# A change to a kernel

A Trainium2 kernel in Tile for eight cores. Each change is traced through the code before it is run; then its result is given, and at the end why.

## The inputs

From the reference program:

~~~python
D_MODEL = 1024
BATCH = 1
SEQ = 256
DEPTH = 1
N_HEADS_ATTN = 8
HEAD_DIM = 64
ROPE_DIM = HEAD_DIM // 4
ROPE_THETA = 500000.0
N_HEADS_IDX = 8
IDX_DIM = 64
TOPK_MAX = 256
Q_BLOCK = 128
N_POOL_GROUPS = 4
POOL_GROUP_DIM = 64
POOL_WINDOWS = (2, 4, 8, 16)
N_MEM = 256
N_HEADS_MEM = 4
N_BRANCHES = 3
N_EXPERTS = 32
TOP_K = 4
D_EXPERT = D_MODEL
SWIGLU_ALPHA = 1.702
SWIGLU_LIMIT = 7.0
MOE_BLOCK = 128
EPS = 1e-6
ATTN_W = N_HEADS_ATTN * HEAD_DIM
POOL_W = N_POOL_GROUPS * POOL_GROUP_DIM
MEM_W = N_HEADS_MEM * HEAD_DIM
IDXQ_W = N_HEADS_IDX * IDX_DIM
IN_SPLITS = (ATTN_W, ATTN_W, ATTN_W, IDXQ_W, IDX_DIM, N_HEADS_IDX, POOL_W, MEM_W)
IN_W = sum(IN_SPLITS)
kernel_name = "hybrid_dsa_pool_memory_moe_block"
_drawn_inputs = setup_float32
def setup_float32(seed: int = 0) -> dict:
    key = jax.random.key(0)
    ks = jax.random.split(key, 24)
    f32 = jnp.float32
    L = DEPTH
    def nrm(k, shape, fan_in):
        return jax.random.normal(k, shape, f32) * (fan_in ** -0.5)
    def gain(k, shape):
        return 1.0 + 0.05 * jax.random.normal(k, shape, f32)
    def bias(k, shape, s=0.02):
        return s * jax.random.normal(k, shape, f32)
    return {
        "x": jax.random.normal(ks[0], (BATCH, SEQ, D_MODEL), f32),
        "mem": jax.random.normal(ks[1], (BATCH, N_MEM, D_MODEL), f32),
        "norm_mix_g": gain(ks[2], (L, D_MODEL)),
        "w_in": nrm(ks[3], (L, D_MODEL, IN_W), D_MODEL),
        "w_gate": nrm(ks[4], (L, D_MODEL, N_BRANCHES * D_MODEL), D_MODEL),
        "b_gate": bias(ks[5], (L, N_BRANCHES * D_MODEL)),
        "w_proj_attn": nrm(ks[6], (L, ATTN_W, D_MODEL), ATTN_W),
        "w_proj_pool": nrm(ks[7], (L, POOL_W, D_MODEL), POOL_W),
        "w_proj_mem": nrm(ks[8], (L, MEM_W, D_MODEL), MEM_W),
        "pool_w_group": nrm(ks[9], (L, N_POOL_GROUPS, POOL_GROUP_DIM, POOL_GROUP_DIM), POOL_GROUP_DIM),
        "pool_scale": gain(ks[10], (L, POOL_W)),
        "mem_norm_g": gain(ks[11], (L, D_MODEL)),
        "w_mem_kv": nrm(ks[12], (L, D_MODEL, 2 * MEM_W), D_MODEL),
        "w_out": nrm(ks[13], (L, D_MODEL, D_MODEL), D_MODEL),
        "norm_ffn_g": gain(ks[14], (L, D_MODEL)),
        "w_router": nrm(ks[15], (L, D_MODEL, N_EXPERTS), D_MODEL),
        "b_router": bias(ks[16], (L, N_EXPERTS), 0.01),
        "w_up": nrm(ks[17], (L, N_EXPERTS, D_MODEL, 2 * D_EXPERT), D_MODEL),
        "b_up": bias(ks[18], (L, N_EXPERTS, 2 * D_EXPERT)),
        "w_down": nrm(ks[19], (L, N_EXPERTS, D_EXPERT, D_MODEL), D_EXPERT),
        "b_down": bias(ks[20], (L, N_EXPERTS, D_MODEL)),
        "norm_final_g": gain(ks[21], (D_MODEL,)),
    }
def setup_float32(seed=0):
    import zlib
    import numpy as np
    out = dict(_drawn_inputs(seed))
    spreads = {}
    factors = {'b_gate': 3.714, 'mem_norm_g': 3.436, 'b_up': 5.587, 'b_down': 6.378}
    for name, (base, spread) in spreads.items():
        noise = np.random.default_rng([zlib.crc32(name.encode()), seed]).standard_normal(out[name].shape)
        drawn = base * np.exp(spread * noise) if base else spread * noise
        out[name] = __import__('jax').numpy.asarray(drawn.astype(out[name].dtype))
    for name, factor in factors.items():
        out[name] = (out[name] * factor).astype(out[name].dtype)
    return out
def setup_inputs():
    return {k: jnp.asarray(v).astype(jnp.bfloat16) for k, v in setup_float32(0).items()}
~~~

## The kernel

This version passes the check below.

~~~python
from contextlib import ExitStack
import numpy as np
import concourse.bass as bass
import concourse.tile as tile
from concourse import mybir
BF = mybir.dt.bfloat16
HF = mybir.dt.float16
F32 = mybir.dt.float32
ACT = mybir.ActivationFunctionType
OP = mybir.AluOpType
AX = mybir.AxisListType
C8 = ("core_a", "core_b", "hbm")
RG = [list(range(8))]
EPS = 1e-6
CAP = 64
DEPTH = 4
NBUF = 33
ALIAS = {
    "gS0": "raw", "th0": "tk", "lt0": "cneg", "gS1": "m0", "th1": "m1", "lt1": "m2",
    "gSo": "smpT", "tho": "sapT", "lto": "Bw", "aT0": "smp", "aT1": "sap", "ysb0": "yb0", "ysb1": "yb1",
    "GT": "junk", "P": "mba", "G": "gt",
}
def input_shard_spec():
    return {
        "w_proj_attn": (None, None, C8),
        "w_proj_pool": (None, None, C8),
        "w_proj_mem": (None, None, C8),
        "w_out": (None, C8, None),
        "w_up": (None, C8, None, None),
        "b_up": (None, C8, None),
        "w_down": (None, C8, None, None),
        "b_down": (None, C8, None),
    }
TAU = np.array([32 * S + 16 * b + i for b in range(2) for S in range(8) for i in range(16)])
def _rope_consts():
    ang = TAU[None, :] * (500000.0 ** (-np.arange(8) / 8.0))[:, None]
    out = np.zeros((16, 2, 256))
    out[0:8, 0], out[8:16, 0] = np.cos(ang), np.cos(ang)
    out[0:8, 1], out[8:16, 1] = np.sin(ang), np.sin(ang)
    return out.astype(np.float16)
def _pool_consts():
    out = np.zeros((4, 128, 512))
    s, t = TAU[:, None], TAU[None, :]
    for g, w in enumerate((2, 4, 8, 16)):
        lo = np.maximum(t + 1 - w, 0)
        B = ((s >= lo) & (s <= t)) / (t + 1 - lo) - (s == t)
        out[g] = np.concatenate([B[0:128], B[128:256]], 1)
    return out.astype(np.float16)
def _causal_consts():
    own = np.arange(256).reshape(8, 32)
    return (np.arange(256)[None, None, :] > own[:, :, None]).astype(np.float16)
KI, KR, KSEL, KM, KB, KG, KW = 0, 128, 256, 320, 448, 456, 472
def _shared_consts():
    K = np.zeros((128, KW))
    p = np.arange(128)
    K[:, KI : KI + 128] = np.eye(128)
    for h in (0, 64):
        for m in range(8):
            K[h + m + 8, KR + h + m] = -1.0
            K[h + m, KR + h + m + 8] = 1.0
    for b in range(2):
        for i in range(16):
            K[p % 16 == i, KSEL + b * 32 + b * 16 + i] = 1.0
    K[:, KM : KM + 128] = (p[:, None] % 32) == (p[None, :] % 32)
    for r in (0, 32):
        for k in range(8):
            K[r + k, KB + k] = 1.0
            K[r + 8, KB + k] = k >= 4
    for j in range(8):
        K[32 * (j // 4) + j % 4, KG + j] = 1.0
        K[32 * (j // 4) + 4 + j % 4, KG + 8 + j] = 1.0
        K[8, KG + 8 + j] = 1.0
    return K.astype(np.float16)
def kernel(tc, ins, outs):
    nc = tc.nc
    kk_d = nc.inline_tensor(_shared_consts(), name="shared_consts")
    rope_d = nc.inline_tensor(_rope_consts(), name="rope_consts")
    pool_d = nc.inline_tensor(_pool_consts(), name="pool_consts")
    caus_d = nc.inline_tensor(_causal_consts(), name="causal_consts")
    pid = nc.sync.partition_id()
    gpid = nc.gpsimd.partition_id()
    grp = pid // 2
    sb = tc.alloc_tile_pool(name="sb", bufs=1)
    wp = tc.alloc_tile_pool(name="wp", bufs=NBUF)
    ps = tc.alloc_tile_pool(name="ps", bufs=1, space=bass.MemoryType.PSUM)
    def T(shape, dt, name, tag=None):
        tag = tag or name
        return sb.tile(shape, dt, name=name, tag=ALIAS.get(tag, tag))
    def Wu(shape, name, dt=BF):
        return wp.tile(shape, dt, name=name, tag="w")
    def dep(d, prev, why):
        tc.add_manual_dep(d.ins, prev.ins.name, mybir.DependencyInfo(mybir.DependencyClass.Sync, mybir.DependencyReason.DATA), reason=why)
    turn = [0]
    def PM(shape, name, dt=F32, tag=None):
        if tag is None:
            tag = "m%d" % (turn[0] % 6)
            turn[0] += 1
        return ps.tile(shape, dt, name=name, tag=tag, bufs=1)
    def PT(shape, name, dt=HF):
        return ps.tile(shape, dt, name=name, tag="t", bufs=2)
    ld = nc.sync.dma_start
    mm = nc.tensor.matmul
    def heat(ps, n):
        for _ in range(n):
            mm(ps, lhsT=warm[:, 0:128], rhs=warm[:], start=True, stop=True)
    ET = mybir.EngineType
    order = ExitStack()
    order.enter_context(tc.manual_schedule(engines={ET.PE, ET.DVE, ET.Activation, ET.Pool}))
    ldg = nc.gpsimd.dma_start
    act = nc.scalar.activation
    vec = nc.vector
    xsb = Wu([128, 2, 1024], "xsb")
    xv = ins["x"][0].rearrange("(S b i) d -> b S i d", S=8, b=2)
    ld(out=xsb[:, 0, :], in_=xv[0])
    nc.scalar.dma_start(out=xsb[:, 1, :], in_=xv[1])
    kk = T([128, KW], HF, "kk")
    nc.scalar.dma_start(out=kk[:], in_=kk_d[:, :])
    gmem = T([128, 256], BF, "gmem")
    nc.scalar.dma_start(out=gmem[:], in_=ins["mem_norm_g"][0].rearrange("(q f) -> q f", q=4).unsqueeze(1).to_broadcast([4, 32, 256]))
    ident = kk[:, KI : KI + 128]
    wi = ins["w_in"][0].rearrange("(p c) f -> p c f", c=8)
    wAB = Wu([128, 2, 8, 128], "wAB")
    wA, wB = wAB[:, 0], wAB[:, 1]
    ld(out=wA[:, :, 64:128], in_=wi[:, :, bass.ds(pid * 64 + 1536, 64)])
    ld(out=wA[:, :, 0:64], in_=wi[:, :, bass.ds(pid * 64, 64)])
    ld(out=wB[:, :, 64:128], in_=wi[:, :, 2048:2112])
    ld(out=wB[:, :, 0:64], in_=wi[:, :, bass.ds(pid * 64 + 512, 64)])
    hist = []
    def paced(out, in_, depth, after=None):
        d = ld(out=out, in_=in_)
        if len(hist) >= depth:
            dep(d, hist[-depth], "pace")
        if after is not None:
            dep(d, after, "scratch first")
        hist.append(d)
    wVu = Wu([128, 2048], "wVu")
    wV = wVu[:, 0:1032].rearrange("p (c f) -> p c f", c=8)
    wmk = wVu[:, 1032:1544].rearrange("p (c f) -> p c f", c=8)
    wmv = wVu[:, 1544:1800].rearrange("p (c f) -> p c f", c=8)
    wG1 = Wu([128, 2, 8, 128], "wG1")
    wG2 = Wu([128, 2048], "wG2")
    wg = [wG1[:, 0], wG1[:, 1], wG2[:, 0:1024].rearrange("p (c f) -> p c f", c=8)]
    wQ = wG2[:, 1024:1536].rearrange("p (c f) -> p c f", c=8)
    Bw = T([128, 512], HF, "Bw")
    wkv = ins["w_mem_kv"][0].rearrange("(c p) f -> p c f", p=128)
    wgv = ins["w_gate"][0].rearrange("(p c) f -> p c f", c=8)
    paced(wV[:, :, 0:64], wi[:, :, bass.ds(pid * 64 + 1024, 64)], 4)
    paced(wQ, wi[:, :, bass.ds(grp * 64 + 2376, 64)], 4)
    paced(wmk, wkv[:, :, bass.ds(grp * 64, 64)], 4)
    paced(wmv, wkv[:, :, bass.ds(pid * 32 + 256, 32)], 4)
    paced(wV[:, :, 64:128], wi[:, :, bass.ds(grp * 64 + 2120, 64)], 4)
    paced(Bw[:], pool_d[bass.ds(grp, 1)].rearrange("o p w -> p (o w)"), 4)
    for k in range(3):
        for c in (0, 4):
            paced(wg[k][:, c : c + 4], wgv[:, c : c + 4, bass.ds(pid * 128 + 1024 * k, 128)], 4)
    wOu = Wu([128, 2048], "wOu")
    wpp = wOu[:, 0:512].rearrange("p (r f) -> p r f", r=4)
    wpa = wOu[:, 512:1024].rearrange("p (r f) -> p r f", r=4)
    wo = wOu[:, 1024:2048]
    paced(wpp[0:64], ins["w_proj_pool"][0].rearrange("(p r) f -> p r f", r=4), 4)
    paced(wpp[64:128], ins["w_proj_mem"][0].rearrange("(p r) f -> p r f", r=4), 4)
    paced(wpa, ins["w_proj_attn"][0].rearrange("(p r) f -> p r f", r=4), 4)
    paced(wo, ins["w_out"][0], 4)
    xxn = Wu([128, 2, 1024], "xxn", HF)
    xT = Wu([128, 8, 256], "xT", HF)
    mTa = Wu([128, 8, 256], "mTa", HF)
    wus, wds = [[] for _ in range(4)], [{} for _ in range(4)]
    tail = []
    def unit(e, u, after=None):
        wuv = ins["w_up"][0, e].rearrange("(c p) f -> p c f", p=128)
        wdv = ins["w_down"][0, e].rearrange("(c p) f -> p c f", p=128)
        whole = e == 3 or (e == 2 and u >= 6)
        if u < 8:
            w = Wu([128, 2048], "wu")
            cuts = [(w[:], wuv[:, u, :])] if whole else [(w[:, 1024 * k : 1024 * k + 1024], wuv[:, u, 1024 * k : 1024 * k + 1024]) for k in range(2)]
            wus[e].append(w)
        elif e < 3:
            c = 2 * (u - 8)
            w = Wu([128, 2, 1024], "wd")
            cuts = [(w[:], wdv[:, c : c + 2, :])] if whole else [(w[:, k, :], wdv[:, c + k, :]) for k in range(2)]
            for k in range(2):
                for f in range(2):
                    wds[e][c + k, f] = w[:, k, f * 512 : f * 512 + 512]
        else:
            f, c = (u - 8) // 2, 4 * ((u - 8) % 2)
            w = Wu([128, 4, 512], "wd")
            if f == 0:
                cuts = [(w[:, k : k + 2, :], wdv[:, c + k : c + k + 2, 0:512]) for k in (0, 2)]
            else:
                cuts = [(w[:, :, o : o + 256], wdv[:, c : c + 4, 512 + o : 768 + o]) for o in (0, 256)]
                tail.append(cuts)
                cuts = [] if c == 0 else [tail[0][0], tail[1][0], tail[0][1], tail[1][1]]
            for k in range(4):
                wds[e][c + k, f] = w[:, k, :]
        for o, i in cuts:
            paced(o, i, 4 if e == 3 and u >= 8 else 3 if len(cuts) == 1 else 4, after)
    for u in range(12):
        unit(0, u)
    mhalf = T([128, 2], F32, "mhalf")
    nc.gpsimd.memset(mhalf[:], -0.5)
    lims = T([128, 2], F32, "lims")
    nc.gpsimd.memset(lims[:, 0:1], 7.0)
    nc.gpsimd.memset(lims[:, 1:2], 0.851 * 7.0)
    wj = T([128, 1], F32, "wj")
    nc.gpsimd.memset(wj[:], 0.0)
    act(wj[:], wj[:], ACT.Tanh)
    gmix = T([128, 8], BF, "gmix")
    ldg(out=gmix[:], in_=ins["norm_mix_g"][0].rearrange("(p c) -> p c", c=8))
    cs = T([128, 2, 256], HF, "cs")
    warm = T([128, 512], BF, "warm")
    vec.memset(warm[:], 0.0)
    vec.memset(cs[:, 0, :], 1.0)
    vec.memset(cs[:, 1, :], 0.0)
    ones = T([128, 256], HF, "ones")
    vec.memset(ones[:], 1.0)
    mo = T([128, 256], BF, "mo")
    ldg(out=mo[:], in_=ins["mem"][0, bass.ds(gpid * 32, 32), :].rearrange("t (q f) -> q t f", q=4))
    with nc.allow_non_contiguous_dma(reason="a column per core"):
        ldg(out=wV[:, :, 128:129], in_=wi[:, :, bass.ds(gpid + 2112, 1)])
    for o in (0, 64):
        ldg(out=cs[o : o + 16], in_=rope_d[:, :, :])
    pw = PM([128, 512], "pw")
    for _ in range(12):
        mm(pw[:], lhsT=warm[:, 0:128], rhs=warm[:], start=True, stop=True)
    junk = T([128, 1024], BF, "junk")
    junk2 = T([128, 1024], BF, "junk2", "B1")
    gmx = T([128, 8], F32, "gmx")
    nbig = T([128, 128], BF, "nbig")
    mfq = T([128, 128], F32, "mfq")
    def rstd(eng, ss, name):
        ms = T([128, 1], F32, name + "ms")
        rs = T([128, 1], F32, name + "rs")
        eng.tensor_scalar(ms[:], ss[:], 1.0 / 1024, EPS, op0=OP.mult, op1=OP.add)
        nc.gpsimd.tensor_tensor(rs[:], ms[:], mhalf[:, 0:1], op=OP.pow)
        return rs
    def transposed(xn, b):
        pt = PT([128, 8, 128], "pt")
        xv = xn[:, b, :].rearrange("p (a c) -> p c a", c=8)
        for c in range(8):
            nc.tensor.transpose(pt[:, c, :], xv[:, c, :], ident)
        return pt
    xss = [T([128, 1], F32, "xss%d" % b) for b in range(2)]
    vec.scalar_tensor_tensor(junk2[:], xsb[:, 0, :], 1.0, xsb[:, 0, :], op0=OP.mult, op1=OP.mult, accum_out=xss[0][:])
    act(junk[:], xsb[:, 1, :], ACT.Square, accum_out=xss[1][:])
    xrs = [rstd(vec, xss[b], "x%d" % b) for b in range(2)]
    vec.tensor_copy(gmx[:], gmix[:])
    vec.tensor_copy(mfq[:], kk[:, KM : KM + 128])
    mss = T([128, 1], F32, "mss")
    act(T([128, 256], BF, "msq", "mkb")[:], mo[:], ACT.Square, accum_out=mss[:])
    for b in range(2):
        vec.tensor_scalar_mul(xxn[:, b, :], xsb[:, b, :], xrs[b][:])
    def scale_cols(b):
        vec.tensor_tensor(xT[:, 0:5, b * 128 : b * 128 + 128], pts[b][:, 0:5, :], gmix[:, 0:5].unsqueeze(2).to_broadcast([128, 5, 128]), op=OP.mult)
        for c in range(5, 8):
            nc.scalar.mul(xT[:, c, b * 128 : b * 128 + 128], pts[b][:, c, :], gmx[:, c : c + 1])
    pts = [transposed(xxn, 0)]
    scale_cols(0)
    psNm = PM([128, 1], "psNm")
    mm(psNm[:], lhsT=mfq[:], rhs=mss[:], start=True, stop=True)
    pts.append(transposed(xxn, 1))
    mrs = rstd(vec, psNm, "m")
    scale_cols(1)
    mxn = T([128, 256], HF, "mxn")
    vec.scalar_tensor_tensor(mxn[:], mo[:], mrs[:], gmem[:], op0=OP.mult, op1=OP.mult)
    scr = T([128, 2, 256], HF, "scr")
    mba = T([128, 2, 256], BF, "mba")
    yMA = T([128, 8, 256], HF, "yMA", "B3")
    yPM, yA = yMA[:, 0:4, :], yMA[:, 4:8, :]
    hr = T([128, 2, 1024], HF, "hr", "B2")
    xall = T([128, 8, 256], HF, "xall")
    gl = T([128, 2, 4], F32, "gl")
    dsts = [scr[:], yPM[0:64], mba[:], yPM[64:128], yA, hr[:, 0, :], hr[:, 1, :], xall[:], gl[:], mTa[:]]
    X_S, X_P, X_B, X_M, X_A, X_H0, X_H1, X_X, X_G, X_K = range(10)
    first = ExitStack()
    cc = first.enter_context(tc.collective(replica_groups=RG, shared_outs=dsts, sems=10))
    def put(k, src, view=None, **kw):
        cc.remote_dma_broadcast_einops(dsts[k] if view is None else view, src, remote_sem=cc.sems[k], **kw)
    def take(k):
        cc.wait_inc(cc.sems[k], 16, acquire=[dsts[k]])
    psA = [PM([128, 256], "psA%d" % g) for g in range(2)]
    for g, w in enumerate((wA, wB)):
        if g == 1:
            ptm = PT([128, 2, 128], "ptm")
            for k in range(2):
                nc.tensor.transpose(ptm[:, k, :], mxn[:, k * 128 : k * 128 + 128], ident)
            mown = T([128, 256], HF, "mown")
            m_own = vec.tensor_copy(mown[:].rearrange("p (k f) -> p k f", k=2), ptm[:])
            put(X_K, mown[:], repeat="R p (a i) -> S p a R i", sizes={"i": 32}, view=mTa[:].rearrange("p a (R i) -> p a R i", R=8))
            for e in range(1, 4):
                for u in range(12):
                    unit(e, u, m_own if (e, u) == (1, 0) else None)
        for c in range(8):
            mm(psA[g][:], lhsT=w[:, c, :], rhs=xT[:, c, :], start=c == 0, stop=c == 7)
    with nc.allow_non_contiguous_dma(reason="a column per core, 32 values"):
        c01 = T([32, 256], HF, "c01")
        ldg(out=c01[:], in_=caus_d[bass.ds(gpid, 1)].rearrange("o p w -> p (o w)"))
        pwg = T([64, 32], BF, "pwg")
        ldg(out=pwg[:], in_=ins["pool_w_group"][0].rearrange("g c (h f) -> h g c f", h=2)[bass.ds(gpid % 2, 1), bass.ds(gpid // 2, 1)].rearrange("a b c f -> c (a b f)"))
        psc = T([32, 1], BF, "psc")
        ldg(out=psc[:], in_=ins["pool_scale"][0, bass.ds(gpid * 32, 32)].unsqueeze(1))
        bg = T([1, 3, 128], BF, "bg")
        ldg(out=bg[:], in_=ins["b_gate"].rearrange("o (k f) -> o k f", k=3)[:, :, bass.ds(gpid * 128, 128)])
    pscf = T([32, 1], F32, "pscf")
    nc.gpsimd.tensor_copy(pscf[:], psc[:])
    raw = T([128, 2, 256], HF, "raw")
    psR = [PM([128, 256], "psR%d" % g) for g in range(2)]
    t1 = T([128, 2, 256], F32, "t1")
    t2 = T([128, 2, 256], F32, "t2")
    qiq = T([128, 256], HF, "qiq")
    kik = T([128, 256], HF, "kik")
    for g, o in enumerate((qiq, kik)):
        nc.scalar.copy(raw[:, g, :], psA[g][:])
        mm(psR[g][:], lhsT=kk[:, KR : KR + 128], rhs=raw[:, g, :], start=True, stop=True)
        vec.tensor_tensor(t2[:, g, :], psA[g][:], cs[:, 0, :], op=OP.mult)
        vec.tensor_tensor(t1[:, g, :], psR[g][:], cs[:, 1, :], op=OP.mult)
        vec.tensor_tensor(o[:], t1[:, g, :], t2[:, g, :], op=OP.add)
    psV = PM([128, 2, 129], "psV")
    for b in range(2):
        for c in range(8):
            mm(psV[:, b, :], lhsT=xT[:, c, b * 128 : b * 128 + 128], rhs=wV[:, c, :], start=c == 0, stop=c == 7)
    iwf = T([128, 2], F32, "iwf")
    vec.tensor_copy(iwf[:], psV[:, :, 128])
    psS = PM([128, 2, 256], "psS")
    for b in range(2):
        mm(psS[:, b, :], lhsT=qiq[64:128, b * 128 : b * 128 + 128], rhs=kik[64:128, :].rearrange("p (b S i) -> p S b i", b=2, S=8), start=True, stop=True)
    scp = T([128, 2, 256], HF, "scp")
    for b in range(2):
        vec.tensor_scalar(scp[:, b, :], psS[:, b, :], 0.0, iwf[:, b : b + 1], op0=OP.max, op1=OP.mult)
    take(X_K)
    put(X_S, scp[:], rearrange="R (S i) b s -> S (R i) b s", sizes={"i": 16})
    vu = T([128, 2, 128], HF, "vu")
    nc.scalar.copy(vu[:], psV[:, :, 0:128])
    psQ = PM([64, 256], "psQ")
    for c in range(8):
        mm(psQ[:], lhsT=wQ[:, c, :], rhs=xT[:, c, :], start=c == 0, stop=c == 7)
    qm = T([64, 256], HF, "qm")
    nc.scalar.copy(qm[:], psQ[:])
    psP = PM([64, 256], "psP")
    for b in range(2):
        mm(psP[:], lhsT=vu[:, b, 64:128], rhs=Bw[:, 256 * b : 256 * b + 256], start=b == 0, stop=b == 1)
    pld = T([64, 256], HF, "pld")
    nc.scalar.copy(pld[:], psP[:])
    psK = PM([64, 256], "psK")
    for a in range(8):
        mm(psK[:], lhsT=wmk[:, 2 * (a % 4) + a // 4, :], rhs=mTa[:, a, :], start=a == 0, stop=a == 7)
    km = T([64, 256], HF, "km")
    nc.scalar.copy(km[:], psK[:])
    psVm = PM([128, 2, 32], "psVm")
    for b in range(2):
        for a in range(8):
            mm(psVm[:, b, :], lhsT=mTa[:, a, b * 128 : b * 128 + 128], rhs=wmv[:, 2 * (a % 4) + a // 4, :], start=a == 0, stop=a == 7)
    psLm = PM([128, 2, 256], "psLm")
    for b in range(2):
        mm(psLm[:, b, :], lhsT=qm[:, b * 128 : b * 128 + 128], rhs=km[:], start=True, stop=True)
    vm = T([128, 2, 32], HF, "vm")
    nc.scalar.copy(vm[:], psVm[:])
    psM = PM([32, 256], "psM")
    mm(psM[:], lhsT=pwg[:], rhs=pld[:], start=True, stop=True)
    yp = T([32, 256], HF, "yp")
    nc.scalar.mul(yp[:], psM[:], pscf[:])
    take(X_S)
    put(X_P, yp[:], repeat="R (a r) f -> S (R a) r f", sizes={"r": 4})
    gt = T([128, 3, 256], HF, "gt")
    def gate(k):
        psG = PM([128, 256], "psG")
        mm(psG[:], lhsT=bg[0:1, k, :], rhs=ones[0:1, :], start=True, stop=False)
        for c in range(8):
            mm(psG[:], lhsT=wg[k][:, c, :], rhs=xT[:, c, :], start=False, stop=c == 7)
        act(gt[:, k, :], psG[:], ACT.Tanh, scale=0.5)
    cneg = T([32, 256], F32, "cneg")
    vec.tensor_scalar(cneg[:], c01[:], -1e30, None, op0=OP.mult)
    vec.tensor_scalar(nbig[:], ident, -1e30, None, op0=OP.mult)
    def softmax_a(psL, name):
        mx = T([128, 2], F32, name + "mx")
        vec.reduce_max(mx[:], psL[:], axis=AX.X)
        nm = T([128, 2], F32, name + "nm")
        vec.tensor_scalar(nm[:], mx[:], -0.125, None, op0=OP.mult)
        p = T([128, 2, 256], HF, name + "p")
        sm = T([128, 2], F32, name + "sm")
        for b in range(2):
            act(p[:, b, :], psL[:, b, :], ACT.Exp, bias=nm[:, b : b + 1], scale=0.125, accum_out=sm[:, b : b + 1])
        return p, sm
    def softmax_b(p, sm, name):
        ri = T([128, 2], F32, name + "ri")
        vec.reciprocal(ri[:], sm[:])
        for b in range(2):
            vec.tensor_scalar_mul(p[:, b, :], p[:, b, :], ri[:, b : b + 1])
        pt = PT([128, 2, 256], "ptp")
        for b in range(2):
            for s in range(2):
                nc.tensor.transpose(pt[:, s, b * 128 : b * 128 + 128], p[:, b, s * 128 : s * 128 + 128], ident)
        return pt
    pm, smm = softmax_a(psLm, "sm")
    psT = PM([32, 256], "psT")
    for b in range(2):
        mm(psT[:], lhsT=kk[:, KSEL + 32 * b : KSEL + 32 * b + 32], rhs=scr[:, b, :], start=b == 0, stop=b == 1)
    tk = T([32, 256], F32, "tk")
    vec.tensor_tensor(tk[:], psT[:], cneg[:], op=OP.add)
    m8 = T([32, 8], F32, "m8")
    for k in range(8):
        vec.max(m8[:], tk[:])
        vec.match_replace(tk[:], m8[:], tk[:], -3e38)
        if k == 1:
            ptm = softmax_b(pm, smm, "sm")
            pTm = T([128, 2, 256], HF, "smpT")
            nc.scalar.copy(pTm[:], ptm[:])
            psYm = PM([32, 256], "psYm")
            gate(0)
            for c in range(2):
                mm(psYm[:], lhsT=vm[:, c, :], rhs=pTm[:, c, :], start=c == 0, stop=c == 1)
            ym = T([32, 256], HF, "ym")
            nc.scalar.copy(ym[:], psYm[:])
            gate(1)
            gate(2)
    mkb = T([32, 256], BF, "mkb")
    tv = tk[:].rearrange("p (S b i) -> p S b i", b=2, S=8)
    cv = c01[:].rearrange("p (S b i) -> p S b i", b=2, S=8)
    for b in range(2):
        vec.scalar_tensor_tensor(mkb[:, 128 * b : 128 * b + 128].rearrange("p (S i) -> p S i", S=8), tv[:, :, b, :], -2e38, cv[:, :, b, :], op0=OP.is_gt, op1=OP.max)
    xo = T([128, 256], BF, "xo")
    g2 = T([128, 256], BF, "g2")
    gf = T([128, 256], BF, "gf")
    wr = T([128, 8, 32], BF, "wr")
    br = T([1, 32], BF, "br")
    bu = T([41, 4, 128], BF, "bu")
    nc.gpsimd.memset(bu[:], 1.0)
    bd = T([4, 1024], BF, "bd")
    put(X_M, ym[:], repeat="R (a r) f -> S (R a) r f", sizes={"r": 4})
    take(X_P)
    ldg(out=xo[:], in_=ins["x"][0, bass.ds(gpid * 32, 32), :].rearrange("t (q f) -> q t f", q=4))
    ldg(out=g2[:], in_=ins["norm_ffn_g"][0].rearrange("(q f) -> q f", q=4).unsqueeze(1).to_broadcast([4, 32, 256]))
    ldg(out=wr[:], in_=ins["w_router"][0].rearrange("(c p) e -> p c e", p=128))
    ldg(out=br[:], in_=ins["b_router"][:, :])
    take(X_M)
    put(X_B, mkb[:], repeat="R (b i) s -> S (R i) b s", sizes={"i": 16})
    ldg(out=bd[:], in_=ins["b_down"][0])
    buv = ins["b_up"][0].rearrange("e (g h k p) -> h g k e p", g=2, h=2, k=4)
    for hb in range(2):
        for g in range(2):
            ldg(out=bu[32 * hb + 4 * g : 32 * hb + 4 * g + 4], in_=buv[hb, g])
    psL = PM([128, 2, 256], "psL")
    take(X_B)
    for b in range(2):
        mm(psL[:, b, :], lhsT=qiq[0:64, b * 128 : b * 128 + 128], rhs=kik[0:64, :], start=True, stop=False)
        mm(psL[:, b, :], lhsT=nbig[:], rhs=mba[:, b, :], start=False, stop=True)
    psPP = [PM([128, 256], "psPP%d" % k) for k in range(2)]
    for k in range(2):
        for r in range(4):
            mm(psPP[k][:], lhsT=wpp[64 * k : 64 * k + 64, r, :], rhs=yPM[64 * k : 64 * k + 64, r, :], start=r == 0, stop=r == 3)
    m1 = T([128, 256], F32, "m1")
    m2 = T([128, 256], F32, "m2")
    m0 = T([128, 256], F32, "m0")
    vec.scalar_tensor_tensor(m1[:], gt[:, 1, :], 1.0, psPP[0][:], op0=OP.add, op1=OP.mult)
    vec.scalar_tensor_tensor(m2[:], gt[:, 2, :], 1.0, psPP[1][:], op0=OP.add, op1=OP.mult)
    vec.tensor_tensor(m1[:], m1[:], m2[:], op=OP.add)
    pa, sma = softmax_a(psL, "sa")
    pta = softmax_b(pa, sma, "sa")
    pTa = T([128, 2, 256], HF, "sapT")
    vec.tensor_copy(pTa[:, 0, :], pta[:, 0, :])
    nc.scalar.copy(pTa[:, 1, :], pta[:, 1, :])
    psY = PM([64, 256], "psY")
    for s in range(2):
        mm(psY[:], lhsT=vu[:, s, 0:64], rhs=pTa[:, s, :], start=s == 0, stop=s == 1)
    ya = T([64, 256], HF, "ya")
    vec.tensor_copy(ya[:], psY[:])
    put(X_A, ya[:], repeat="R (a r) f -> S (R a) r f", sizes={"r": 4})
    iot = T([128, 256], HF, "iot")
    U = T([128, 128], HF, "U")
    nc.gpsimd.iota(iot[:], pattern=[[1, 256]], base=0, channel_multiplier=0, allow_small_or_imprecise_dtypes=True)
    nc.gpsimd.affine_select(out=U[:], in_=ones[:, 0:128], compare_op=OP.is_gt, fill=0.0, base=0, pattern=[[1, 128]], channel_multiplier=-1)
    take(X_A)
    psPA = PM([128, 256], "psPA")
    for r in range(4):
        mm(psPA[:], lhsT=wpa[:, r, :], rhs=yA[:, r, :], start=r == 0, stop=r == 3)
    mg = T([128, 256], HF, "mg")
    for b in range(2):
        o = slice(128 * b, 128 * b + 128)
        vec.scalar_tensor_tensor(m0[:, o], gt[:, 0, o], 1.0, psPA[:, o], op0=OP.add, op1=OP.mult)
        vec.tensor_tensor(mg[:, o], m0[:, o], m1[:, o], op=OP.add)
    hp = T([128, 2, 1024], HF, "hp", "B1")
    for b in range(2):
        psH = [PM([128, 512], "psH") for f in range(2)]
        for f in range(2):
            mm(psH[f][:], lhsT=mg[:, b * 128 : b * 128 + 128], rhs=wo[:, f * 512 : f * 512 + 512], start=True, stop=True)
        nc.scalar.mul(hp[:, b, 0:512], psH[0][:], 0.5)
        vec.tensor_scalar_mul(hp[:, b, 512:1024], psH[1][:], 0.5)
        put(X_H0 + b, hp[:, b, :], rearrange="R (S i) f -> S (R i) f", sizes={"i": 16})
    take(X_H0)
    take(X_H1)
    def fold(ps, r, qs=(0, 1, 2, 3)):
        for q in qs:
            for b in range(2):
                mm(ps[32 * q : 32 * q + 32, :], lhsT=kk[:, KSEL + 32 * b : KSEL + 32 * b + 32], rhs=r[:, b, 256 * q : 256 * q + 256], start=b == 0, stop=b == 1)
    def row_rstd(h, PSP, name):
        ss = T([128, 1], F32, name + "ss")
        act(T([128, 256], BF, name + "sq", "mkb")[:], h[:], ACT.Square, accum_out=ss[:])
        psN = PSP([128, 1], name + "psN")
        mm(psN[:], lhsT=mfq[:], rhs=ss[:], start=True, stop=True)
        ms = T([128, 1], F32, name + "ms")
        vec.tensor_scalar(ms[:], psN[:], 1.0 / 1024, EPS, op0=OP.mult, op1=OP.add)
        rs = T([128, 1], F32, name + "rs")
        nc.gpsimd.tensor_tensor(rs[:], ms[:], mhalf[:, 0:1], op=OP.pow)
        return rs
    psHs = PM([128, 256], "psHs")
    fold(psHs, hr)
    h = T([128, 256], F32, "h")
    vec.tensor_tensor(h[:], psHs[:], xo[:], op=OP.add)
    rs2 = row_rstd(h, PM, "n2")
    psLg = PM([32, 32], "psLg")
    mm(psLg[:], lhsT=ones[0:1, 0:32], rhs=br[:], start=True, stop=False)
    xn2 = T([128, 256], HF, "xn2")
    vec.scalar_tensor_tensor(xn2[:], h[:], rs2[:], g2[:], op0=OP.mult, op1=OP.mult)
    put(X_X, xn2[:], repeat="R (q i) f -> S (R i) q f", sizes={"i": 16})
    ptx = PT([128, 2, 128], "ptx")
    for k in range(2):
        nc.tensor.transpose(ptx[:, k, :], xn2[:, k * 128 : k * 128 + 128], ident)
    xT2 = T([128, 2, 128], HF, "xT2")
    vec.tensor_copy(xT2[:], ptx[:])
    for q in range(4):
        for k in range(2):
            mm(psLg[:], lhsT=xT2[:, k, 32 * q : 32 * q + 32], rhs=wr[:, 2 * q + k, :], start=False, stop=(q == 3 and k == 1))
    pw = PM([128, 512], "pw2")
    for _ in range(10):
        mm(pw[:], lhsT=warm[:, 0:128], rhs=warm[:], start=True, stop=True)
    lg = T([32, 32], F32, "lg")
    vec.tensor_copy(lg[:], psLg[:])
    t8 = T([32, 8], F32, "t8")
    vec.max(t8[:], lg[:])
    nv = T([32, 1], F32, "nv")
    vec.tensor_scalar(nv[:], t8[:, 0:1], -1.0, None, op0=OP.mult)
    ex = T([32, 32], F32, "ex")
    act(ex[:], lg[:], ACT.Exp, bias=nv[:])
    gm = T([32, 32], F32, "gm")
    gs = T([32, 1], F32, "gs")
    vec.scalar_tensor_tensor(gm[:], lg[:], t8[:, 3:4], ex[:], op0=OP.is_ge, op1=OP.mult, accum_out=gs[:])
    gi = T([32, 1], F32, "gi")
    vec.reciprocal(gi[:], gs[:])
    gts = T([32, 32], F32, "gts")
    vec.tensor_scalar_mul(gts[:], gm[:], gi[:])
    put(X_G, gts[:], rearrange="R (b i) (S e) -> S (R i) b e", sizes={"i": 16})
    take(X_X)
    take(X_G)
    first.close()
    ldg(out=gf[:], in_=ins["norm_final_g"].rearrange("(q f) -> q f", q=4).unsqueeze(1).to_broadcast([4, 32, 256]))
    glb = T([128, 2, 4], HF, "glb")
    vec.tensor_copy(glb[:], gl[:])
    mk = T([128, 2, 4], HF, "mk")
    vec.tensor_scalar(mk[:], gl[:], 0.0, None, op0=OP.is_gt)
    psPos = PM([128, 2, 4], "psPos")
    mm(psPos[:, 0, :], lhsT=U[:], rhs=mk[:, 0, :], start=True, stop=True)
    mm(psPos[:, 1, :], lhsT=ones[:, 0:128], rhs=mk[:, 0, :], start=True, stop=False)
    mm(psPos[:, 1, :], lhsT=U[:], rhs=mk[:, 1, :], start=False, stop=True)
    pos = T([128, 2, 4], F32, "pos")
    vec.tensor_scalar(pos[:], mk[:], -1000.0, 1000.0, op0=OP.mult, op1=OP.add)
    vec.tensor_tensor(pos[:], pos[:], psPos[:], op=OP.add)
    P = T([128, 8, CAP], HF, "P")
    G = T([128, 8, CAP], HF, "G")
    posv = pos[:].rearrange("p b e -> p (b e)").unsqueeze(2).to_broadcast([128, 8, CAP])
    glv = gl[:].rearrange("p b e -> p (b e)").unsqueeze(2).to_broadcast([128, 8, CAP])
    vec.tensor_tensor(P[:], iot[:, 0:CAP].unsqueeze(1).to_broadcast([128, 8, CAP]), posv, op=OP.is_equal)
    vec.tensor_tensor(G[:], P[:], glv, op=OP.mult)
    psC = PM([128, 4], "psC")
    for b in range(2):
        mm(psC[:], lhsT=ones[:, 0:128], rhs=mk[:, b, :], start=b == 0, stop=b == 1)
    GT = T([128, 4, 256], HF, "GT")
    gT4 = T([4, 2, 128], HF, "gT4")
    accs = []
    def init_gates():
        pt4 = PT([4, 2, 128], "pt4")
        for b in range(2):
            nc.tensor.transpose(pt4[:, b, :], glb[:, b, :], ident)
        nc.scalar.copy(gT4[:], pt4[:])
    def init_scatter():
        for e2 in range(2):
            ptg = PT([128, 2, 256], "ptg")
            for k in range(2):
                for b in range(2):
                    for o in (0, 64):
                        nc.tensor.transpose(ptg[o : o + 64, k, b * 128 : b * 128 + 128], G[:, 4 * b + 2 * e2 + k, :], ident)
            nc.scalar.mul(GT[:, 2 * e2 : 2 * e2 + 2, :], ptg[:], -0.5)
    def init_sums():
        for b in range(2):
            accs.append([PM([128, 512], "acc%d%d" % (b, f), tag="m%d" % (2 * b + f)) for f in range(2)])
            for f in range(2):
                mm(accs[b][f][:], lhsT=gT4[:, b, :], rhs=bd[:, f * 512 : f * 512 + 512], start=True, stop=False)
    init_gates()
    for _ in range(2):
        mm(pw[:], lhsT=warm[:, 0:128], rhs=warm[:], start=True, stop=True)
    init_sums()
    cm = T([128, 1], F32, "cm")
    vec.reduce_max(cm[:], psC[:], axis=AX.X)
    flag = T([128, 1], mybir.dt.int32, "flag")
    vec.tensor_scalar(flag[:], cm[:], CAP + 0.5, None, op0=OP.is_gt)
    xg = T([128, 8, 4 * CAP], HF, "xg")
    for dp in range(4):
        psX = PM([128, 2, 4 * CAP], "psX", tag="m%d" % (4 + dp)) if dp < 2 else PT([128, 2, 4 * CAP], "psX", F32)
        for k in range(2):
            dc = dp * 2 + k
            for b in range(2):
                mm(psX[:, k, :], lhsT=xall[:, dp * 2 + b, k * 128 : k * 128 + 128], rhs=P[:, 4 * b : 4 * b + 4, :], start=b == 0, stop=b == 1)
        if dp % 2 == 0:
            nc.scalar.copy(xg[:, 2 * dp : 2 * dp + 2, :], psX[:])
        else:
            vec.tensor_copy(xg[:, 2 * dp : 2 * dp + 2, :], psX[:])
    init_scatter()
    def swiglu(pu, aT, n, tag):
        rl = T([128, n[0], n[1]], F32, "gS" + tag, "gS" + tag)
        act(rl[:], pu[0], ACT.Relu, bias=lims[:, 0:1], scale=-1.0)
        th = T([128, n[0], n[1]], F32, "th" + tag, "th" + tag)
        act(th[:], rl[:], ACT.Tanh, bias=lims[:, 1:2], scale=-0.851)
        lt = T([128, n[0], n[1]], F32, "lt" + tag, "lt" + tag)
        vec.tensor_scalar(lt[:], pu[1], -6.0, 8.0, op0=OP.max, op1=OP.min)
        vec.scalar_tensor_tensor(lt[:], rl[:], -7.0, lt[:], op0=OP.add, op1=OP.mult)
        vec.scalar_tensor_tensor(aT, th[:], 1.0, lt[:], op0=OP.add, op1=OP.mult)
    def up(e, hbs, aT):
        pus = []
        for hb in hbs:
            pu = PM([128, 8, CAP], "pu", tag="m%d" % (4 + hb))
            r = 32 * hb
            mm(pu[:], lhsT=bu[r : r + 9, e, :], rhs=kk[r : r + 9, KB : KB + 8].unsqueeze(2).to_broadcast([9, 8, CAP]), start=True, stop=False)
            pus.append(pu)
        for c in range(8):
            for hb, pu in zip(hbs, pus):
                for k in range(8):
                    j = 4 * hb + k % 4 + 8 * (k // 4)
                    mm(pu[:, k, :], lhsT=wus[e][c][:, j * 128 : j * 128 + 128], rhs=xg[:, c, e * CAP : e * CAP + CAP], start=False, stop=c == 7 and k == 7)
        for hb, pu in zip(hbs, pus):
            swiglu((pu[:, 0:4, :], pu[:, 4:8, :]), aT[:, 4 * hb : 4 * hb + 4, :], (4, CAP), str(hb))
    def up_last(e, pu, cs):
        if 0 in cs:
            for g in range(2):
                pu.append(PM([128, 8, CAP], "pu", tag="m%d" % (4 + g)))
                mm(pu[g][:], lhsT=bu[:, e, :], rhs=kk[0:41, KG + 8 * g : KG + 8 * g + 8].unsqueeze(2).to_broadcast([41, 8, CAP]), start=True, stop=False)
        for c in cs:
            for g in range(2):
                for j in range(8):
                    mm(pu[g][:, j, :], lhsT=wus[e][c][:, (8 * g + j) * 128 : (8 * g + j) * 128 + 128], rhs=xg[:, c, e * CAP : e * CAP + CAP], start=False, stop=c == 7 and j == 7)
    def swiglu_last(pu, aT):
        rl = T([128, 8, CAP], F32, "rl", "t1")
        act(rl[:], pu[0][:], ACT.Relu, bias=lims[:, 0:1], scale=-1.0)
        lt = T([128, 8, CAP], F32, "lt", "t2")
        vec.tensor_scalar(lt[:], pu[1][:], -6.0, 8.0, op0=OP.max, op1=OP.min)
        th = T([128, 8, CAP], F32, "th", "hp2")
        act(th[:], rl[:], ACT.Tanh, bias=lims[:, 1:2], scale=-0.851)
        vec.scalar_tensor_tensor(lt[:], rl[:], -7.0, lt[:], op0=OP.add, op1=OP.mult)
        for o in (0, 4):
            vec.scalar_tensor_tensor(aT[:, o : o + 4, :], th[:, o : o + 4, :], 1.0, lt[:, o : o + 4, :], op0=OP.add, op1=OP.mult)
    def evict(e, f, py, ysb):
        o = f * 512
        if f == 0:
            vec.tensor_copy(ysb[:, 0:512], py[:])
        else:
            nc.scalar.copy(ysb[:, 512:1024], py[:])
    def pairs(e, f, js, aT, py, lo=0, hi=512):
        for j in js:
            for o in range(2):
                mm(py[64 * o : 64 * o + 64, lo:hi], lhsT=aT[:, j + o, :], rhs=wds[e][j + o, f][:, lo:hi], start=j == 0, stop=j == 6)
    def down(e, aT):
        ysb = T([128, 1024], HF, "ysb%d" % e, "ysb%d" % (e % 2))
        pys = [PT([128, 512], "py", F32) for f in range(2)]
        for js in ((0, 2), (4, 6)):
            for f in range(2):
                pairs(e, f, js, aT, pys[f])
        for f in range(2):
            evict(e, f, pys[f], ysb)
        return ysb
    def comb(e, f, ysb, lo=0, hi=512):
        for b in range(2):
            mm(accs[b][f][:, lo:hi], lhsT=GT[:, e, b * 128 : b * 128 + 128], rhs=ysb[:, f * 512 + lo : f * 512 + hi], start=False, stop=e == 3)
    def act_tile(e):
        return T([128, 8, CAP], HF, "aT%d" % e, "aT%d" % (e % 2))
    def overflow():
        pu_pad = PT([128, 512], "pu_pad", F32)
        heat(pu_pad[:], 48)
        for e in range(4):
            P2 = T([128, 2, 192], HF, "P2_%d" % e, "scr")
            G2 = T([128, 2, 192], HF, "G2_%d" % e, "scp")
            for b in range(2):
                vec.tensor_scalar(P2[:, b, :], iot[:, CAP:256], pos[:, b, e : e + 1], None, op0=OP.is_equal)
                vec.tensor_scalar(G2[:, b, :], P2[:, b, :], gl[:, b, e : e + 1], -0.5, op0=OP.mult, op1=OP.mult)
            xg2 = T([128, 8, 192], HF, "xg2_%d" % e, "B2")
            for dc in range(8):
                psx = PT([128, 192], "psx", F32)
                for b in range(2):
                    mm(psx[:], lhsT=xall[:, (dc // 2) * 2 + b, (dc % 2) * 128 : (dc % 2) * 128 + 128], rhs=P2[:, b, :], start=b == 0, stop=b == 1)
                vec.tensor_copy(xg2[:, dc, :], psx[:])
            GT2 = [T([128, 256], HF, "GT2_%d" % e, "qiq"), T([64, 256], HF, "GT3_%d" % e, "kik")]
            for k, (lo, n) in enumerate(((0, 128), (128, 64))):
                ptx = PT([n, 2, 128], "ptx2")
                for b in range(2):
                    nc.tensor.transpose(ptx[:, b, :], G2[:, b, lo : lo + n], ident)
                vec.tensor_copy(GT2[k][:], ptx[:])
            aT2 = T([128, 8, 192], HF, "aT2_%d" % e, "aT2")
            wuv = ins["w_up"][0, e].rearrange("(c p) f -> p c f", p=128)
            wdv = ins["w_down"][0, e].rearrange("(c p) f -> p c f", p=128)
            for j in range(8):
                wt = T([128, 2, 8, 128], BF, "wt", "B1")
                for k in range(2):
                    ldg(out=wt[:, k], in_=wuv[:, :, 1024 * k + 128 * j : 1024 * k + 128 * j + 128])
                pug = PT([128, 2, 192], "pug", F32)
                for k in range(2):
                    r = 32 * (j // 4)
                    o = KB + 4 * k + j % 4
                    mm(pug[:, k, :], lhsT=bu[r : r + 9, e, :], rhs=kk[r : r + 9, o : o + 1].to_broadcast([9, 192]), start=True, stop=False)
                    for c in range(8):
                        mm(pug[:, k, :], lhsT=wt[:, k, c, :], rhs=xg2[:, c, :], start=False, stop=c == 7)
                swiglu((pug[:, 0:1, :], pug[:, 1:2, :]), aT2[:, j : j + 1, :], (1, 192), "o")
            for q in range(4):
                wt = T([128, 8, 256], BF, "wt2", "B1")
                ldg(out=wt[:], in_=wdv[:, :, 256 * q : 256 * q + 256])
                for k, (lo, n) in enumerate(((0, 128), (128, 64))):
                    py2 = PT([n, 256], "py2", F32)
                    for j in range(8):
                        mm(py2[:], lhsT=aT2[:, j, lo : lo + n], rhs=wt[:, j, :], start=j == 0, stop=j == 7)
                    y2 = T([n, 256], HF, "y2", "mba")
                    vec.tensor_copy(y2[:], py2[:])
                    for b in range(2):
                        mm(accs[b][q // 2][:, (q % 2) * 256 : (q % 2) * 256 + 256], lhsT=GT2[k][:, b * 128 : b * 128 + 128], rhs=y2[:], start=False, stop=False)
    mp = T([128, 2, 1024], HF, "mp", "B1")
    mr = T([128, 2, 1024], HF, "mr", "B2")
    oall = T([128, 2, 1024], BF, "oall", "B3")
    halves = [oall[:, :, 512 * k : 512 * k + 512] for k in range(2)]
    second = ExitStack()
    cols = ((0, 512), (512, 768), (768, 1024))
    def send(k, lo, hi, srcs, n):
        vec.tensor_copy(mp[:, 0, lo : lo + n], srcs[0])
        nc.scalar.copy(mp[:, 1, lo : lo + n], srcs[1])
        c2.remote_dma_broadcast_einops(mr[:, :, lo:hi], mp[:, :, lo:hi], remote_sem=c2.sems[k], rearrange="R (S i) b f -> S (R i) b f", sizes={"i": 16})
    aTs = [act_tile(0), act_tile(1)]
    pu3 = []
    up(0, (0,), aTs[0])
    up(0, (1,), aTs[0])
    for e in range(3):
        if e < 2:
            up(e + 1, (0,), aTs[e + 1])
        y = down(e, aTs[e])
        if e == 2:
            up_last(3, pu3, (0, 1))
        if e < 2:
            up(e + 1, (1,), aTs[e + 1])
        for f in range(2):
            comb(e, f, y)
        if e < 2:
            aTs.append(act_tile(e + 2))
    over = nc.values_load(flag[0:1, 0:1], min_val=0, max_val=1)
    with tc.If(over):
        overflow()
    c2 = second.enter_context(tc.collective(replica_groups=RG, shared_outs=[mr[:, :, lo:hi] for lo, hi in cols] + halves, sems=5))
    ysb = T([128, 1024], HF, "ysb3", "ysb1")
    pys = [PT([128, 512], "py", F32) for f in range(2)]
    up_last(3, pu3, range(2, 8))
    swiglu_last(pu3, aTs[3])
    heat(pys[1][:], 4)
    pairs(3, 0, (0, 2, 4, 6), aTs[3], pys[0])
    nc.scalar.copy(ysb[:, 0:512], pys[0][:])
    pairs(3, 1, (0, 2), aTs[3], pys[1], 0, 256)
    qb = [PM([128, 512], "qb", tag="m4"), PT([128, 512], "qb", F32)]
    heat(qb[0][:], 2)
    comb(3, 0, ysb)
    send(0, 0, 512, [accs[b][0][:] for b in range(2)], 512)
    pairs(3, 1, (4, 6), aTs[3], pys[1], 0, 256)
    nc.scalar.copy(ysb[:, 512:768], pys[1][:, 0:256])
    comb(3, 1, ysb, 0, 256)
    send(1, 512, 768, [accs[b][1][:] for b in range(2)], 512)
    py4 = PM([128, 512], "py4", tag="m5")
    pairs(3, 1, (0, 2, 4, 6), aTs[3], py4, 256, 512)
    nc.scalar.copy(ysb[:, 768:1024], py4[:, 256:512])
    for b in range(2):
        mm(qb[b][:, 0:256], lhsT=ident, rhs=mp[:, b, 768:1024], start=True, stop=False)
    for b in range(2):
        mm(qb[b][:, 0:256], lhsT=GT[:, 3, b * 128 : b * 128 + 128], rhs=ysb[:, 768:1024], start=False, stop=True)
    send(2, 768, 1024, [qb[b][:, 0:256] for b in range(2)], 256)
    heat(py4[:], 6)
    for k, (lo, hi) in enumerate(cols):
        c2.wait_inc(c2.sems[k], 16, acquire=[mr[:, :, lo:hi]])
    psF = PM([128, 256], "psF", tag="m5")
    fold(psF, mr)
    hf = T([128, 256], F32, "hf")
    vec.tensor_tensor(hf[:], psF[:], h[:], op=OP.add)
    rsf = row_rstd(hf, lambda s, n: PM(s, n, tag="m4"), "nf")
    of = T([128, 256], BF, "of")
    vec.scalar_tensor_tensor(of[:], hf[:], rsf[:], gf[:], op0=OP.mult, op1=OP.mult)
    ov = outs[0][0].rearrange("(p b) f -> p b f", b=2)
    for q in range(4):
        c2.remote_dma_broadcast_einops(oall[:, :, 256 * q : 256 * q + 256], of[32 * q : 32 * q + 32, :], remote_sem=c2.sems[3 + q // 2], repeat="R (i b) f -> S (R i) b f", sizes={"i": 16})
    for k in range(2):
        c2.wait_inc(c2.sems[3 + k], 32, acquire=[halves[k]])
    second.close()
    for k, eng in enumerate((nc.sync, nc.scalar)):
        eng.dma_start(out=ov[:, :, 512 * k : 512 * k + 512], in_=oall[:, :, 512 * k : 512 * k + 512])
    order.close()
    ps.release()
    wp.release()
    sb.release()
~~~

## The check

Each version is built for the chip and then run in the instruction-level simulator with its race detector on. The run must end, and the outputs must be finite and agree with the reference within bounds. A version can fail by a data race, a semaphore race, a deadlock, NaN or inf, wrong values, a read of memory that it has not written, or a refusal by the build. The simulator fills memory that was never written with NaN and refuses most reads of bytes that still belong to an earlier tile. Tile gives a tile its slot at its first write; tiles of one tag take their slots in the order in which the code first writes them, while other ready work may be reordered; a deadlock over slots is found when the kernel is built. The race detector takes semaphore waits and drains, with what follows from them, as order. Queue order serves between TensorE's matmuls and transposes, except in the row-tile case below; on another engine it does not order a compute instruction's write after an earlier compute instruction's read, whatever the distance. It also counts as data races, when nothing orders them, two engines on one PSUM bank and 32-partition quadrant, reads included; two matmuls from different row tiles of one tiling mode into one bank and quadrant; and two Pool instructions in which different Q7 cores both read or both write the same 16 partitions, the cores being counted from each operand's start partition. A wait on an engine's compute instruction covers its earlier compute instructions. Most reads of SBUF or PSUM bytes last written under another tensor's name are refused, padding included.

## Change 1, to the kernel above

~~~diff
--- before.py
+++ after.py
@@ -666,7 +666,7 @@
         return ysb
     def comb(e, f, ysb, lo=0, hi=512):
         for b in range(2):
-            mm(accs[b][f][:, lo:hi], lhsT=GT[:, e, b * 128 : b * 128 + 128], rhs=ysb[:, f * 512 + lo : f * 512 + hi], start=False, stop=e == 3)
+            mm(accs[b][f][:, lo:hi], lhsT=GT[:, e, b * 128 : b * 128 + 128], rhs=ysb[:, f * 512 + lo : f * 512 + hi], start=False, stop=e == 3 or (e == 2 and f == 1))
     def act_tile(e):
         return T([128, 8, CAP], HF, "aT%d" % e, "aT%d" % (e % 2))
     def overflow():
@@ -749,24 +749,28 @@
     ysb = T([128, 1024], HF, "ysb3", "ysb1")
     pys = [PT([128, 512], "py", F32) for f in range(2)]
     up_last(3, pu3, range(2, 8))
+    mpre = T([128, 2, 512], HF, "mpre", "xall")
+    vec.tensor_copy(mpre[:, 0, :], accs[0][1][:])
+    nc.scalar.copy(mpre[:, 1, :], accs[1][1][:])
+    qa = accs[0][1], accs[1][1]
     swiglu_last(pu3, aTs[3])
-    heat(pys[1][:], 4)
+    qb = [PM([128, 512], "qb", tag="m%d" % (4 + b)) for b in range(2)]
+    heat(pys[1][:], 3)
+    for b in range(2):
+        mm(qa[b][:, 0:256], lhsT=ident, rhs=mpre[:, b, 0:256], start=True, stop=False)
     pairs(3, 0, (0, 2, 4, 6), aTs[3], pys[0])
+    for b in range(2):
+        mm(qb[b][:, 0:256], lhsT=ident, rhs=mpre[:, b, 256:512], start=True, stop=False)
     nc.scalar.copy(ysb[:, 0:512], pys[0][:])
-    pairs(3, 1, (0, 2), aTs[3], pys[1], 0, 256)
-    qb = [PM([128, 512], "qb", tag="m4"), PT([128, 512], "qb", F32)]
-    heat(qb[0][:], 2)
+    pairs(3, 1, (0, 2, 4, 6), aTs[3], pys[1], 0, 256)
+    vec.tensor_copy(ysb[:, 512:768], pys[1][:, 0:256])
     comb(3, 0, ysb)
+    comb(3, 1, ysb, 0, 256)
     send(0, 0, 512, [accs[b][0][:] for b in range(2)], 512)
-    pairs(3, 1, (4, 6), aTs[3], pys[1], 0, 256)
-    nc.scalar.copy(ysb[:, 512:768], pys[1][:, 0:256])
-    comb(3, 1, ysb, 0, 256)
-    send(1, 512, 768, [accs[b][1][:] for b in range(2)], 512)
-    py4 = PM([128, 512], "py4", tag="m5")
+    py4 = PT([128, 512], "py4", F32)
     pairs(3, 1, (0, 2, 4, 6), aTs[3], py4, 256, 512)
+    send(1, 512, 768, [qa[b][:, 0:256] for b in range(2)], 256)
     nc.scalar.copy(ysb[:, 768:1024], py4[:, 256:512])
-    for b in range(2):
-        mm(qb[b][:, 0:256], lhsT=ident, rhs=mp[:, b, 768:1024], start=True, stop=False)
     for b in range(2):
         mm(qb[b][:, 0:256], lhsT=GT[:, 3, b * 128 : b * 128 + 128], rhs=ysb[:, 768:1024], start=False, stop=True)
     send(2, 768, 1024, [qb[b][:, 0:256] for b in range(2)], 256)
~~~

### Trace

1. Hunks in order.
- `comb`: `stop` is now also true for e=2, f=1 (banks m1 and m3).
- New tile `mpre` [128,2,512] fp16 under tag `xall`, filled from `accs[0][1]` (m1) by VectorE and `accs[1][1]` (m3) by ScalarE. `qa` names those two PSUM tiles.
- `qb` moves from tags m4 and `t` to m4 and m5. The heat counts change.
- Identity matmuls put `mpre` columns 0:256 back into `qa` and columns 256:512 into `qb`.
- `pairs(3, 1, …)` for columns 0:256 runs in one go, and `ysb[:, 512:768]` is evicted by VectorE.
- `send(1)` takes n=256 from `qa`. `py4` moves from m5 to tag `t`. The identity matmuls that read `mp[:, b, 768:1024]` are removed.

2. The `stop` flag. For e=0 and 1 nothing changes. For e=2, f=0 stays open and f=1 ends its group. The Trainium skill's PSUM page says `last_mm` acts the same as 0x0 and the bits stay set until the next `first_mm`, so data is untouched. Does a later matmul need that group? `comb(3, 1, ysb, 0, 256)` adds to the bank with start=False, but a `start=True` identity matmul precedes it. Inside `overflow()` matmuls with start=False follow the stop; by the same rule they still add on the chip. Whether the branch runs depends on more than 64 tokens for one expert, against a mean of 256·4/32 = 32.

3. Space and slot of `mpre`. It needs 2·512·2 = 2048 B per partition; `xall` is 8·256·2 = 4096 B, so the tag does not grow. Who still uses `xall`? The gather `lhsT=xall[:, dp * 2 + b, …]` is done before `up(0, …)`, and `overflow()` reads it inside the If, which is traced before `mpre`. No later line names it.

4. Could a peer still write into `xall`'s bytes? It is destination X_X of `first`. `take(X_X)` waits for 16 with `acquire=[dsts[k]]`, and the gather follows that wait. `mpre`'s first write waits for the release, hence for the gather matmuls. The second collective lists `mr` and `halves` only, so no late remote write targets these bytes.

5. Is `mpre` fully written before it is read? VectorE writes `mpre[:, 0, :]`, 512 columns; ScalarE writes `mpre[:, 1, :]`. The matmuls read `mpre[:, b, 0:256]` and `mpre[:, b, 256:512]`. All 1024 elements per partition are covered under the new name.

6. The copies' sources. m1 and m3 were last written by `comb(2, 1, y)` or by the If; both precede in the code on the same tiles, giving a RAW wait. Two engines on one bank? VectorE reads m1, ScalarE m3, while TensorE runs `up_last` on m4 and m5. The banks are distinct. Each instruction has one PSUM input.

7. Restarting `qa`. `mm(qa[b][:, 0:256], lhsT=ident, rhs=mpre[:, b, 0:256], start=True, stop=False)` clears the bits of the whole bank and overwrites columns 0:256. It overwrites bytes just copied, so it waits on the copy both as reader of the bank and as producer of `mpre`. Is something lost in columns 256:512? They keep old data with clear bits, but no later line reads them: `send(1)` reads `qa[b][:, 0:256]` only. The other half lives in `mpre[:, b, 256:512]`.

8. `qb` at m4 and m5. These slots hold `pu3[0]` and `pu3[1]`. Their last readers are the Relu on `pu3[0][:]` and the clamp on `pu3[1][:]`, both in `swiglu_last`, before `qb`'s first matmul in code. That matmul follows `pairs(3, 0, …)`, which needs `aTs[3]`, the end of both chains. No slot cycle here.

9. Arithmetic by columns. 0:512: `comb(3, 0)` finishes `accs[b][0]`, sent as `mp` 0:512. 512:768: `mpre` 0:256 plus GT·ysb[512:768] in `qa`. 768:1024: `mpre` 256:512 plus GT·ysb[768:1024] in `qb`, stop=True. Every column gets experts 0 to 2 once and expert 3 once. The fp16 rounding of a partial sum now hits 512:768 too, where before only 768:1024 had it; that is a small extra rounding before the fp16 send.

10. `pairs(3, 1, (0, 2, 4, 6), …, pys[1], 0, 256)`. j=0 starts on partitions 0:64 and then 64:128, disjoint quadrants; j=6 stops. The heat before it fills the same bank, then `start` overwrites. The operands span 128 partitions, so all matmuls share one row tile. VectorE then reads columns 0:256, all written.

11. Tag `t`, two slots. First writes run `pys[1]` (heat), `pys[0]`, `py4`. `py4` needs a released slot: `pys[1]` ends with the VectorE copy to `ysb[:, 512:768]`, `pys[0]` with the ScalarE copy to `ysb[:, 0:512]`. Does either wait for a TensorE instruction behind `py4`? No: both depend on `pairs` calls ahead of it.

12. Engine orders at the tail. ScalarE: ysb 0:512, send 0, send 1, ysb 768:1024, send 2. Send 1 waits for `comb(3, 1)`, which TensorE issues before `py4`. TensorE's final `qb` matmuls wait for ScalarE's last ysb copy, which waits for `py4`'s pairs, already ahead. VectorE: `mpre`, the `swiglu_last` work, ysb 512:768, then the sends. No loop of waits closes.

13. `mp` against sends in flight. Earlier send 1 wrote 512:1024; now sends write 0:512, 512:768 and 768:1024, disjoint, each before its own broadcast. The removed identity matmuls took their wait with them, and no other line read `mp[:, b, 768:1024]` for them.

14. After the sends, `heat(py4[:], 6)` overwrites all of `py4`; its only reader is the `ysb[:, 768:1024]` copy, a tracked same-tile access. `psF` at m5 follows the read of `qb[1]` in send 2, and the norm's tile at m4 follows the read of `qb[0]`. Semaphore counts and `cols` are unchanged.

15. Weighing. No fault was met. The riskiest access is the `start=True` write into `qa`, which throws away a bank holding live sums; it is closed by the two `mpre` copies of all 512 columns before it and by `send(1, 512, 768, [qa[b][:, 0:256] …], 256)`. Left over is some doubt about reusing a collective's destination tag, which the `take(X_X)` acquire and the gather's reads cover. The forecast is a pass.

Verdict before the run: it passes the check (chance of passing: 87 in 100).

### Result

The version passed the check.

## Why change 1 passed

A near version was refused by the build:

~~~text
ValueError: Not enough space for pool "wp" with 132 kb per partition, max_allocated=0 in MemoryType.SB. There was 130.59375 kb per partition left
Pool allocated at kernel.py:102
~~~

From that version to this one:

~~~diff
--- before.py
+++ after.py
@@ -750,5 +750,5 @@
     pys = [PT([128, 512], "py", F32) for f in range(2)]
     up_last(3, pu3, range(2, 8))
-    mpre = T([128, 2, 512], HF, "mpre")
+    mpre = T([128, 2, 512], HF, "mpre", "xall")
     vec.tensor_copy(mpre[:, 0, :], accs[0][1][:])
     nc.scalar.copy(mpre[:, 1, :], accs[1][1][:])
~~~

The place most easily broken is space, in `mpre = T([128, 2, 512], HF, "mpre", "xall")`. The tile needs 2·512·2 = 2048 B per partition. `wp` needs 33 slots of 4096 B, the 132 kb in the message.

In the near version `T([128, 2, 512], HF, "mpre")` opened a tag of its own in `sb`. The build found 130.59375 kb left, 1440 B short, and refused `wp`. Without those 2048 B, 132.59375 kb would be left, 608 B to spare. The deciding rule is visible in the code and the message: a tag with no tile before it adds bytes to `sb`, whereas a tile under an existing tag shares its slot, sized to the largest tile. `xall` holds 8·256·2 = 4096 B, so it does not grow.

Sharing is sound because the old content is dead. `take(X_X)` acquires `xall`, the gather reads it before `up(0, (0,), aTs[0])`, `overflow()` reads it before `mpre` is written, and the second collective names only `mr` and `halves`.

The sums survive too: both `mpre` copies take all 512 columns before the `start=True` matmuls restart `qa`. Columns 256:512 return through `qb`. No run of a version without those copies is shown.

On a chip. No chip run of this version is shown, and a pass in the simulator leaves that open.

The trace in hindsight. The forecast was right. Step 3 decided it: 2048 B inside a 4096 B tag, and no use of `xall` after the If. The near version's refusal fits its figure: with 2048 B on a new tag the build came out 1440 B short, which puts the spare without them at 608 B. The trace did not form the total or say how thin that spare was. Recounted against the code: banks m1 and m3 for `qa`, m4 and m5 for `qb`, the order of first writes on tag `t`, and the column ranges of `mp`. Step 4 puts the wait in `take(X_X)`, but that call only declares the count and holds no engine, and it is the gather's own reads of the acquired `xall` that wait for it. The pass settles, for the simulator, step 15's doubt about reusing a collective's destination tag. Overflow with real tokens is not shown to have run.

To carry over. When a change adds an SBUF tile to a kernel whose pools nearly fill the memory, check whether it opens a new tag or shares one; if it shares, check its size against that slot and that every local reader and remote writer of the old tile is finished.
